# A change to a kernel

A Trainium2 kernel in raw Bass. Each change is traced through the code before it is run; then its result is given, and at the end why.

## The inputs

From the reference program:

~~~python
D_MODEL = 1024
BATCH = 1
SEQ = 512
DEPTH = 2
N_MIXERS = 3
HEAD_DIM = 64
DIFF_HEADS = D_MODEL // (2 * HEAD_DIM)
ATTN_QBLOCK = 128
DIL_HEADS = D_MODEL // HEAD_DIM
DIL_PATTERNS = ((128, 1), (512, 4), (2048, 16))
DIL_QBLOCK = 64
RWKV_HEADS = D_MODEL // HEAD_DIM
DECAY_LORA = 64
AAA_LORA = 64
GATE_LORA = 128
MEM_LEN = 256
XATT_HEADS = 4
D_FF = 2816
CONV_WIDTH = 3
ALPHA = (2 * DEPTH) ** 0.25
BETA = (8 * DEPTH) ** -0.25
LN_EPS = 1e-5
GN_EPS = 64e-5
NEG_INF = -1e30
N_A = len(range(0, DEPTH, N_MIXERS))
N_B = len(range(1, DEPTH, N_MIXERS))
N_C = len(range(2, DEPTH, N_MIXERS))
DEPTH_2 = 1
CHUNK = 64
GLA_HEADS = 4
GLA_DK = 64
GLA_DV = 128
GLA_GATE_RANK = 16
GLA_TAU = 16.0
ATT_HEADS = 8
ATT_DH = 64
IDX_HEADS = 8
IDX_DH = 32
TOPK_MAX = 256
Q_BLOCK = CHUNK
REL_BUCKETS = 32
REL_MAX_DIST = 128
N_GROUPS = 4
EXPERTS_PER_GROUP = 8
N_EXPERTS = N_GROUPS * EXPERTS_PER_GROUP
EXPERT_TOPK = 2
D_EXPERT = 128
EPS = 1e-6
GLA_QK_W = GLA_HEADS * GLA_DK
def setup_inputs(seed=0):
    out = dict(first_inputs(seed))
    for name, value in second_inputs(seed + 1).items():
        if name != "x":
            out[name + "_2"] = value
    return out
def setup_inputs(seed=0):
    import zlib
    import numpy as np
    out = dict(_drawn_inputs(seed))
    spreads = {}
    factors = {'diff_lambda': 5.7,
     'diff_subln': 3.174,
     'ffn_conv_b': 3.189,
     'g_gla_2': 10.674,
     'g_q_2': 8.0,
     'g_k_2': 8.0,
     'b_rg_2': 26.809,
     'b_re_2': 17.576,
     'rel_bias_2': 4.168,
     'g_ffn_2': 2.86}
    for name, (base, spread) in spreads.items():
        noise = np.random.default_rng([zlib.crc32(name.encode()), seed]).standard_normal(out[name].shape)
        drawn = base * np.exp(spread * noise) if base else spread * noise
        out[name] = jnp.asarray(drawn.astype(out[name].dtype))
    for name, factor in factors.items():
        out[name] = (out[name] * factor).astype(out[name].dtype)
    return out
~~~

## The kernel

This version passes the check below. Parts that the changes do not touch are left out, as marked.

~~~python
import math
from contextlib import ExitStack
import numpy as np
import concourse.bass as bass
from concourse import mybir
F32 = mybir.dt.float32
F32R = mybir.dt.float32r
ALU = mybir.AluOpType
ACT = mybir.ActivationFunctionType
AX_X = mybir.AxisListType.X
P = 128
T = 512
TT = T // P
D = 1024
KC = D // P
# ... lines 16 to 18 left out
UC = 256
# ... lines 20 to 39 left out
class Lin:
    def __init__(self, base, step=0, reg=None):
        self.base, self.step, self.reg = base, step, reg
    def __add__(self, k):
        return Lin(self.base + k, self.step, self.reg)
    def __mul__(self, k):
        return Lin(self.base * k, self.step * k, self.reg)
    def half(self):
        assert self.step % 2 == 0
        return Lin(self.base // 2, self.step // 2, self.reg)
    @property
    def v(self):
        return self.base if self.reg is None or self.step == 0 else self.reg * self.step + self.base
    def at(self):
        return slice(self.base, self.base + 1) if self.reg is None or self.step == 0 else bass.ds(self.v, 1)
def tables():
# ... lines 56 to 76 left out
    large = 8 + sum((n >= b).astype(int) for b in (12, 16, 23, 32, 46, 64, 91))
# ... lines 78 to 82 left out
def program(nc, a, out):
    with ExitStack() as ctx:
# ... lines 85 to 87 left out
        def sem(name):
            return ctx.enter_context(nc.semaphore(name))
        X = at("X", 0, [P, KC, T])
# ... lines 91 to 105 left out
        acc_q = at("acc_q", 205.75, [P, T])
# ... lines 107 to 170 left out
        s_z02 = at("s_z02", A0 + 54, [P, 2, T])
        gate_a = at("gate_a", A0 + 38, [P, KC, T])
        gate_b = at("gate_b", A0 + 14, [P, KC, T])
        gh = at("gh", 114, [P, TT, T], F32R)
        gl = at("gl", 122, [P, TT, T], F32R)
        sh = at("sh", 130, [P, TT, T], F32R)
        sl = at("sl", 138, [P, TT, T], F32R)
        s_z13 = (at("s_z13a", 136, [P, T]), at("s_z13b", 144, [P, T]))
        g_st = at("g_st", 130, [P, 2, 8, P])
        i_r = at("i_r", 142, [P, 2, T])
        ps = ctx.enter_context(nc.psum_tensor("ps", [P, 8, T], F32))
        flat = ps[:, :, :].rearrange("p b n -> p (b n)")
        scratch = nc.dram_tensor("cw_scratch", [EXPERTS, T], F32).ap()
        zscratch = nc.dram_tensor("z_scratch", [8, 1024], F32).ap()
        zcopies = nc.dram_tensor("z_copies", [8, P, 1024], F32).ap()
        negm = small[:, 0:16].rearrange("p (b n) -> p b n", b=2)
        sums = small[:, 16:32].rearrange("p (b n) -> p b n", b=2)
        rec = small[:, 32:48].rearrange("p (b n) -> p b n", b=2)
        mx = small[:, 48:64].rearrange("p (b n) -> p b n", b=2)
        neglam = small[:, 64:65]
        lam_s = small[:, 65:67]
        lam_e = small[:, 67:69]
        subln8 = small[:, 69:70]
        idle = small[:, 120:121]
        eps_ln, eps_rms = small[:, 121:122], small[:, 122:123]
        m8 = small[:, 72:80]
        inv_slope = small[:, 112:120]
        wi_row = small[:, 80:112].rearrange("p (t n) -> p t n", t=TT)
        U_ATT = (0, 66)
        U_WO = (12, 102)
        U_MEM = (16, 106)
        U_MQ = (24, 114)
        U_MO = (28, 118)
        U_FF = (32, 122)
        U_QI, U_SM, U_QA, U_KA, U_VA, U_RA, U_QB, U_KB, U_VB, U_GA, U_GB, U_BR, U_OUT, U_RT, U_EX = (
            156, 157, 158, 159, 160, 162, 164, 166, 168, 170, 174, 178, 186, 190, 191)
        UNITS = 239
        raw_in = [sem("raw_in0"), sem("raw_in1")]
        hi_done, lo_done = sem("hi_done"), sem("lo_done")
        chunk_done = sem("chunk_done")
        drained = [sem("drained0"), sem("drained1")]
        x_in = [sem(f"x_in{n}") for n in range(4)]
        const_in, p_in, m_in, lam_in, z_in, zs_out = (
            sem(n) for n in ("const_in", "p_in", "m_in", "lam_in", "z_in", "zs_out"))
        zc_out, mean_mm, keep_mm = sem("zc_out"), sem("mean_mm"), sem("keep_mm")
        par_s = sem("par_s")
        z_mm, z_cp = sem("z_mm"), sem("z_cp")
        lam_d, lam_x = sem("lam_d"), sem("lam_x")
        ones_set = sem("ones_set")
# ... lines 220 to 226 stand in the diff
            sem("d_" + n) for n in ("half", "tr", "ptr", "pv", "osb", "st", "ln", "on", "z"))
        ah_ready, al_ready = sem("ah_ready"), sem("al_ready")
        lbias_in = sem("lbias_in")
        l_qk, l_scored, l_negm, l_exp, l_rec, l_mix, l_tr, l_ptr, l_pv, l_ah, l_al = (
            sem("l_" + n) for n in ("qk", "scored", "negm", "exp", "rec", "mix", "tr", "ptr", "pv", "ah", "al"))
        mh_done, ml_done = sem("mh_done"), sem("ml_done")
        x_qk, x_max, x_negm, x_exp, x_rec, x_mix, x_tr, x_ptr, x_pv, x_ah, x_al = (
            sem("x_" + n) for n in ("qk", "max", "negm", "exp", "rec", "mix", "tr", "ptr", "pv", "ah", "al"))
        sm_done, wi_tr, wi_s, i_qk, i_relu, i_acc, i_max, i_cut, i_mask, i_edge = (
            sem(n) for n in ("sm_done", "wi_tr", "wi_s", "i_qk", "i_relu", "i_acc", "i_max", "i_cut",
                             "i_mask", "i_edge"))
        wa_in, g_z, g_abs, g_la, g_lat, g_tot, g_ex, g_kd, g_u, g_state, g_o, g_sq, g_st_mm, g_ln, g_n, g_y, \
            g_hh, g_ll = (sem(n) for n in ("wa_in", "g_z", "g_abs", "g_la", "g_lat", "g_tot", "g_ex", "g_kd", "g_u",
                                           "g_state", "g_o", "g_sq", "g_st_mm", "g_ln", "g_n", "g_y", "g_hh",
                                           "g_ll"))
        q_sq, q_mm, q_ln, q_n = (sem("q_" + n) for n in ("sq", "mm", "ln", "n"))
        sz_in = [sem("sz_in0"), sem("sz_in1")]
        gated = sem("gated")
        s_bm, s_qk, s_scored, s_negm, s_exp, s_rec, s_mix, s_tr, s_ptr, s_pv, s_hh, s_ll = (
            sem("s_" + n) for n in ("bm", "qk", "scored", "negm", "exp", "rec", "mix", "tr", "ptr", "pv", "hh", "ll"))
        b_sum = sem("b_sum")
        rt_cp = sem("rt_cp")
        rb_in, r_step, r_act, cw_tr, cw_cp, cw_out = (sem(n) for n in ("rb_in", "r_step", "r_act", "cw_tr", "cw_cp",
                                                                      "cw_out"))
        mw_in = [sem("mw_in0"), sem("mw_in1")]
# ... lines 252 to 258 stand in the diff
            first = 6 + 9 * (pg // 2) + 4 * (pg % 2) + j
            if pg < DIL_H // 2 - 1 and j < 3:
                return [(Lin(U_ATT[1] + first), pg + 1, j, None)]
            if pg >= DIL_H // 2 - 2:
                return []
            group = pg // 2 + 1
            if pg % 2 == 0:
                return [(Lin(U_ATT[1] + first), None, 0, group)]
            return [(Lin(U_ATT[1] + first + k), None, k + 1, group) for k in range(2)]
        def dil_first():
            return ([(Lin(U_ATT[1] + p), 0, p, None) for p in range(3)]
                    + [(Lin(U_ATT[1] + 3 + p), None, p, 0) for p in range(3)])
        DIFF_ITEMS = DIFF_H * TT
        def diff_units(n):
            g, k = n // 8, n % 8
            if g == 3:
                return []
            return [(Lin(3 * (g + 1) + q // 4), q // 4, q % 4) for q in range(3 * k // 2, 3 * (k + 1) // 2)]
        def l_e(n, hd):
            return l_e01[:, 2 * (n % 3) + hd] if n % 3 < 2 else l_e2[:, hd]
        SHARED_STEPS = 4 * TT
        def s_e(n, hd):
            return s_e012[:, n % 4, hd] if n % 4 < 3 else s_e3[:, hd]
        def s_z(p, hd):
            return s_z13[hd][:] if p % 2 else s_z02[:, hd]
        def i_m(i, a, b):
            row = P * (i * (i + 1) // 2)
            return i_mask_of[:, row + a:row + b]
        DIL_TAIL = DIL_H // 2 * TT - 6
        def flip_bank(n, turn):
            return (3, 0, 1)[turn] if n >= DIL_TAIL else 3
        DIL_STEPS = [(pg, j) for pg in range(DIL_H // 2) for j in range(TT)]
        def slot_of(u):
            assert u.step % 2 == 0
            return u.base % 2
        def emptied(eng, u):
            eng.wait_ge(drained[slot_of(u)], (u.half() * 2 + 2).v)
        def over(eng, u0, n, body, peel=2):
            peel = min(peel, n)
            for k in range(peel):
                body(Lin(u0 + k), Lin(k))
            pairs = (n - peel) // 2
            if pairs > 1:
                with eng.Fori(0, pairs) as i:
                    for k in range(peel, peel + 2):
                        body(Lin(u0 + k, 2, i), Lin(k, 2, i))
            else:
                for k in range(peel, peel + 2 * pairs):
                    body(Lin(u0 + k), Lin(k))
# ... lines 308 to 311 left out
        def _(sp):
# ... lines 313 to 330 left out
            for n in range(4):
                sp.dma_start(X[:, 2 * n:2 * n + 2, :], a["x"][:, 2 * n:2 * n + 2, :]).then_inc(x_in[n], 16)
# ... lines 333 to 344 left out
            def after_attention(layer, w_o):
# ... lines 346 to 355 left out
                u0, f0 = U_FF[layer], 0
# ... lines 357 to 384 left out
            square(Lin(U_QI), w_in, C_QI)
# ... lines 386 to 414 left out
            for k in range(4):
                square(Lin(U_GA + k), w_in, C_GA + k * UC)
# ... lines 417 to 431 left out
            w_up = a["w_up_2"][0].rearrange("e (k p) n -> p (e k) n", p=P)
            w_down = a["w_down_2"][0].rearrange("e p n -> p e n")
            def expert_weights(u, e):
                load(u, (lambda s: raw[:, s, :, 0:P], w_gate[:, bass.ds((e * KC).v, KC), :]),
                     (lambda s: raw[:, s, :, P:UC], w_up[:, bass.ds((e * KC).v, KC), :]))
            def combine_weights(e):
                b = e.base % 2
                if e.base >= 2:
                    sp.wait_ge(m_y, (e + -1).v)
                sp.dma_start(m_w[:, b, :], scratch[e.at(), :].to_broadcast([P, T])).then_inc(mw_in[b], 16)
            for part in range(EXPERTS // PART_EXPERTS):
                u0, e0 = U_EX + part * (PART_EXPERTS + 4), part * PART_EXPERTS
                def expert(u, k):
                    expert_weights(u, k + e0)
                    combine_weights(k + e0)
                if part == 0:
                    expert_weights(Lin(u0), Lin(0))
                    expert_weights(Lin(u0 + 1), Lin(1))
                    sp.wait_ge(xh_ready, KC * 8 + 1)
                    sp.dma_start(m_rb[:, 0:EXPERTS], a["b_re_2"].to_broadcast([P, EXPERTS])).then_inc(rb_in, 16)
                    sp.dma_start(m_rb[:, EXPERTS:36], a["b_rg_2"].to_broadcast([P, GROUPS])).then_inc(rb_in, 16)
                    expert_weights(Lin(u0 + 2), Lin(2))
                    expert_weights(Lin(u0 + 3), Lin(3))
                    sp.wait_ge(cw_out, 16)
                    for k in range(4):
                        combine_weights(Lin(k))
                    over(sp, u0 + 4, PART_EXPERTS - 4, lambda u, k: expert(u, k + 4), peel=0)
                else:
                    over(sp, u0, PART_EXPERTS, expert)
                h = PART_EXPERTS // 2
                over(sp, u0 + PART_EXPERTS, 4, lambda u, k: load(
                    u, (lambda s: raw[:, s, 0:h, :], w_down[:, e0:e0 + h, bass.ds((k * UC).v, UC)]),
                    (lambda s: raw[:, s, h:KC, :], w_down[:, e0 + h:e0 + 2 * h, bass.ds((k * UC).v, UC)])))
            for k in range(4):
                u = UNITS - 4 + k
                sp.wait_ge(drained[u % 2], u // 2 * 2 + 2)
                sp.dma_start(out[:, 2 * k:2 * k + 2, :], X[:, 2 * k:2 * k + 2, :]).then_inc(o_out, 16)
            sp.wait_ge(o_out, 64)
        @block.gpsimd
        def _(pool):
            def low(u, n=UC):
                s = slot_of(u)
                pool.wait_ge(hi_done, (u + 1).v)
                pool.tensor_tensor(wl[:, s, 0:4, 0:n], raw[:, s, 0:4, 0:n], wh[:, s, 0:4, 0:n].bitcast(F32),
                                   ALU.subtract)
                pool.tensor_tensor(wl[:, s, 4:8, 0:n], raw[:, s, 4:8, 0:n], wh[:, s, 4:8, 0:n].bitcast(F32),
                                   ALU.subtract).then_inc(lo_done, 1)
            def lows(first, last, n=UC):
                assert (last - first) % 2 == 0 and first % 2 == 0
# ... lines 481 to 487 stand in the diff
                if i == 0:
                    pool.wait_ge(sz_in[p % 2], 32 * (p // 2) + 32)
                if n == 0:
                    pool.wait_ge(i_mask, TT)
                    pool.wait_ge(g_ll, TT)
                for hd in range(2):
                    if n >= 4:
                        pool.wait_ge(s_tr, 2 * (n - 4) + hd + 1)
                    pool.tensor_tensor(s_e(n, hd)[:, 0:w], s_z(p, hd)[:, z0:z0 + w], i_m(i, 0, w), ALU.add
                                       ).then_inc(s_bm, 1)
                if n >= 5 and n % 4 == 1:
                    low(Lin(U_GA + 2 + n // 4 - 1))
            low(Lin(U_GB + 1))
            lows(U_GB + 2, U_BR)
            lows(U_BR, U_OUT, P)
            lows(U_OUT, UNITS - 1)
            low(Lin(UNITS - 1))
        @block.scalar
        def _(act):
            def high(u, n=UC):
                s = slot_of(u)
                if u.step == 0 and u.base >= UNITS:
                    return
                act.wait_ge(raw_in[s], (u.half() * 32 + 32).v)
                if u.base >= 2:
                    act.wait_ge(chunk_done, (u * 2 + -2).v)
                act.activation(wh[:, s, :, 0:n], raw[:, s, :, 0:n], ACT.Copy).then_inc(hi_done, 1)
            def bank(j):
                return ps[:, j]
            def done(u, j):
                act.wait_ge(chunk_done, (u * 2 + (j + 1)).v)
            def copy_half(u, j, dst, func=ACT.Copy, scale=1.0):
                done(u, j)
                act.activation(dst(j), bank(j), func, scale=scale).then_inc(drained[slot_of(u)], 1)
            def copy_out(u, dst, func=ACT.Copy, scale=1.0):
                copy_half(u, 0, dst, func, scale)
                high(u + 2)
                copy_half(u, 1, dst, func, scale)
            def exp_and_ln():
                act.preload_act_table_set("natural_log_exp_and_others")
            exp_and_ln()
            for c in range(KC):
                act.wait_ge(x_in[c // 2], 16)
                act.activation(xh[:, c], X[:, c], ACT.Copy).then_inc(xh_ready, 1)
                if c == 1:
                    high(Lin(0))
            high(Lin(1))
            act.wait_ge(lam_d, 4)
            act.activation(lam_e, lam_s, ACT.Exp).then_inc(lam_x, 1)
            act.wait_ge(p_in, 16)
            act.activation(subln8, par[:, 0, R_SUBLN:R_SUBLN + 1], ACT.Copy, scale=1 - LAMBDA_INIT).then_inc(par_s, 1)
            def bias_line():
                act.wait_ge(z_mm, 2)
                for j in range(2):
                    act.activation(zline[:, j * T:(j + 1) * T], ps[0:8, 5 + j], ACT.Copy).then_inc(z_cp, 1)
# ... lines 543 to 556 left out
            def diff_copy(n):
# ... lines 558 to 561 left out
                act.activation(d_pt[:, h % 2, :, i * P:(i + 1) * P],
                               ps[:, 6 + n % 2].rearrange("p (k q) -> p k q", k=TT), ACT.Copy).then_inc(d_ptr, 1)
            def diff_head(h, stage):
                if stage == 0:
# ... lines 566 to 568 left out
                    act.activation(d_o[:], ps[:, 2], ACT.Copy).then_inc(d_osb, 1)
# ... lines 570 to 572 left out
                elif stage == 1:
# ... lines 574 to 577 left out
                else:
                    act.wait_ge(d_on, h + 1)
                    act.activation(ps[:, 3], t2[:, 0], ACT.Copy, scale=subln8).then_inc(d_z, 1)
                    act.wait_ge(d_z, h + 1)
                    act.activation(ah[:, h], ps[:, 3], ACT.Copy).then_inc(ah_ready, 1)
# ... lines 583 to 615 left out
                    high(u + 2)
                    copy_half(u, 1, lambda j: l_k[:, pg % 2, p])
                else:
                    done(u, 1)
                    high(u + 2)
            def dil_exp(n, hd):
                m = n % 2
                act.wait_ge(l_negm, 2 * n + hd + 1)
                act.activation(l_e(n, hd), l_e(n, hd), ACT.Exp, bias=negm[:, hd, m:m + 1],
                               scale=0.125 * SLOPES[2 * (n // TT) + hd], accum_out=sums[:, hd, m:m + 1]
                               ).then_inc(l_exp, 1)
            def dil_copy(n, turn):
                act.wait_ge(l_tr, 3 * n + turn + 1)
                if n >= 2:
                    act.wait_ge(l_pv, n - 1)
                act.activation(l_pt[:, n % 2, turn], ps[:, flip_bank(n, turn)], ACT.Copy).then_inc(l_ptr, 1)
            def dil_high(pg):
                act.wait_ge(l_pv, TT * pg + TT)
                act.activation(ah[:, pg], ps[:, 2], ACT.Copy).then_inc(l_ah, 1)
            def dil_step(n, units):
                if n >= TT + 2 and n % TT == 2:
                    dil_high(n // TT - 1)
                if n - 2 >= DIL_TAIL:
                    for turn in range(3):
                        dil_copy(n - 2, turn)
                        if turn < 2:
                            dil_exp(n, turn)
                    return
                dil_exp(n, 0)
                if n >= 2:
                    dil_copy(n - 2, 0)
                dil_exp(n, 1)
                if n >= 2:
                    dil_copy(n - 2, 1)
                for k, (u, pg, p, group) in enumerate(units):
                    if k == 0 and group is None:
                        copy_half(u, 0, lambda j: l_q[:, pg % 2, p], scale=inv_slope[:, pg:pg + 1])
                    if k == 0 and n >= 2:
                        dil_copy(n - 2, 2)
                    done(u, 1)
                    high(u + 2)
                    if group is None:
                        copy_half(u, 1, lambda j: l_k[:, pg % 2, p])
                if not units:
                    dil_copy(n - 2, 2)
            def norm(n, g_row, b_row=None, keep=False, memory=None):
                event, on_act = NORM_AT[n]
                if b_row is not None:
                    act.wait_ge(mean_mm, n + 1)
# ... lines 665 to 670 stand in the diff
                    if n == 6:
                        act.wait_ge(keep_mm, KC)
                    else:
                        act.wait_ge(stat_mm, n)
                    act.activation(rstd[:], ps[:, SQUARE], ACT.Ln, bias=eps_rms).then_inc(ln_act, 1)
                act.wait_ge(ln_act, on_act - 1)
                act.activation(ps[:, RSTD], rstd[:], ACT.Exp, scale=-0.5).then_inc(ln_act, 1)
                for c in range(KC):
                    act.wait_ge(nrm, KC * n + c + 1)
                    z = X[:, c] if keep else ps[:, 2 + c % 2]
                    by_class = z.rearrange("p (j u) -> p u j", j=TT) if n == 2 else z
                    as_u_j = (lambda x: x.rearrange("p (u j) -> p u j", j=TT)) if n == 2 else (lambda x: x)
                    if not keep and c >= 2:
                        act.wait_ge(xl_ready, KC * event + c - 1)
                    if b_row is None:
                        act.activation(z, t2[:, c % 2], ACT.Copy, scale=par[:, 0, g_row + c:g_row + c + 1]
                                       ).then_inc(z_ready, 1)
                    else:
                        act.activation(by_class, as_u_j(t2[:, c % 2]), ACT.Identity,
                                       scale=par[:, 0, g_row + c:g_row + c + 1],
                                       bias=par[:, 0, b_row + c:b_row + c + 1]).then_inc(z_ready, 1)
                    act.wait_ge(z_ready, KC * n + c + 1)
                    if keep:
                        if c >= 2:
                            act.wait_ge(keep_mm, c - 1)
                        act.activation(zz[:, c % 2], z, ACT.Square).then_inc(sq_done, 1)
                    else:
                        act.activation(xh[:, c], z, ACT.Copy).then_inc(xh_ready, 1)
                    if memory is not None and c in (1, 4, 7):
                        memory((c + 2) // 3)
            def squares(u, k, n):
                for j in range(2):
                    square_one(u, k, n, j)
            def square_one(u, k, n, j):
                c = k * 2 + j
                act.wait_ge(drained[slot_of(u)], (u.half() * 2 + (j + 1)).v)
                act.wait_ge(acc_q_done, (c + KC * min(n, 6)).v)
                act.activation(t2[:, j:j + 1], X[:, c.at(), :], ACT.Square).then_inc(sq_done, 1)
            def residual(u0, n):
                def body(u, k):
                    square_one(u, k, n, 0)
                    done(u, 1)
                    high(u + 2)
                    square_one(u, k, n, 1)
                for k in range(3):
                    body(Lin(u0 + k), Lin(k))
                squares(Lin(u0 + 3), Lin(3), n)
                done(Lin(u0 + 3), 1)
                high(Lin(u0 + 5))
# ... lines 720 to 722 left out
            def memory(layer):
                for b in range(4):
                    act.wait_ge(m_in, 16 * layer + 16)
                    act.activation(mh[:, 2 * b:2 * b + 2, :], memory_in[:, 2 * b:2 * b + 2, :], ACT.Copy
                                   ).then_inc(mh_done, 1)
            def after_attention(layer):
# ... lines 729 to 744 left out
                def memory_unit(k):
                    u = Lin(u0 + k)
                    if k < 4:
                        done(u, 0)
                        act.activation(x_k[:, 2 * k], bank(0)[:, 0:M], ACT.Copy).then_inc(drained[slot_of(u)], 1)
                    done(u, 1)
                    high(u + 2)
                    if k < 4:
                        act.activation(x_k[:, 2 * k + 1], bank(1)[:, 0:M], ACT.Copy).then_inc(drained[slot_of(u)], 1)
# ... lines 754 to 756 left out
                def queries(u, k):
                    for j in range(2):
# ... lines 759 to 761 left out
                        act.activation(x_q[:, (k * 2 + j).at(), :], ps[:, j:j + 1],
                                       ACT.Copy).then_inc(drained[slot_of(u)], 1)
                over(act, U_MQ[layer], 4, queries)
                for i in range(TT + 2):
# ... lines 766 to 775 left out
                    if i >= 2:
# ... lines 777 to 779 left out
                        act.activation(x_pt[:, :, (i - 2) * P:(i - 1) * P],
                                       flat[:, s:s + 1024].rearrange("p (k q) -> p k q", k=8), ACT.Copy
                                       ).then_inc(x_ptr, 1)
                for c in range(KC):
                    act.wait_ge(x_pv, KC * layer + c + 1)
                    act.activation(ah[:, c], ps[:, 4 + c % 4], ACT.Copy).then_inc(x_ah, 1)
                residual(U_MO[layer], n0 + 1)
                norm(n0 + 1, R_LNG + 8 * (n0 + 1), R_LNB + 8 * (n0 + 1))
                u0, f0 = U_FF[layer], 0
                for part, width in enumerate(HIDDEN_PARTS):
                    def hidden(u, k):
# ... lines 791 to 800 left out
                        act.activation(ah[:, k.at(), :], f_y[:, b:b + 1], ACT.Copy).then_inc(f_hh, 1)
# ... lines 802 to 816 left out
            for n in range(len(DIL_STEPS) - 2, len(DIL_STEPS)):
                for turn in range(3):
                    dil_copy(n, turn)
# ... lines 820 to 822 left out
            def unit(u, dst, func=ACT.Copy, scale=1.0):
# ... lines 824 to 826 left out
            unit(U_QI, lambda j: i_q[:, j])
            s = U_SM % 2
            done(Lin(U_SM), 0)
            act.activation(sm_t[0:80, :], ps[0:80, 0, :], ACT.Copy).then_inc(sm_done, 1)
            done(Lin(U_SM), 1)
            high(Lin(U_SM + 2))
            act.activation(i_k[:], ps[:, 1], ACT.Copy).then_inc(drained[s], 1)
            act.sem_inc(drained[s], 1)
            act.wait_ge(wi_tr, 1)
            act.activation(wi_row, ps[:, 4, 0:32].rearrange("p (t n) -> p t n", t=TT), ACT.Copy, scale=1 / 16
# ... lines 837 to 846 left out
            for k in range(2):
                u = Lin(U_VA + k)
                for j in range(2):
# ... lines 850 to 852 left out
                    act.activation(g_v[:, 2 * j:2 * j + 2, k * UC:(k + 1) * UC],
                                   bank(j).rearrange("p (t n) -> p t n", t=2), ACT.Copy
# ... lines 855 to 876 left out
            def gla_squares(h):
# ... lines 878 to 880 left out
                act.activation(zz[:, h % 2], ps[:, 4 + h], ACT.Copy).then_inc(g_sq, 1)
# ... lines 882 to 891 left out
            def gla_high(h):
                act.wait_ge(g_y, h + 1)
                act.activation(gh[:, h], zz[:, h % 2], ACT.Copy).then_inc(g_hh, 1)
# ... lines 895 to 906 left out
            def shared_values(k, j):
                u = Lin(U_VB + k)
                done(u, j)
                act.activation(s_v[:, 2 * j:2 * j + 2, k * UC:(k + 1) * UC],
                               bank(2 * k + j).rearrange("p (t n) -> p t n", t=2), ACT.Copy
# ... lines 912 to 938 left out
            def shared_copy(n, hd):
# ... lines 940 to 943 left out
                act.activation(s_pt[:, hd, 0:w], ps[:, 6 + hd, 0:w], ACT.Copy).then_inc(s_ptr, 1)
            def gate_raw(u, k, j):
# ... lines 946 to 948 left out
                act.activation(gate_a[:, 2 * k + j], bank(j), ACT.Copy).then_inc(drained[slot_of(u)], 1)
# ... lines 950 to 955 left out
            for n in range(SHARED_STEPS + 2):
# ... lines 957 to 961 left out
                if n >= TT + 2 and n % TT == 2:
                    p = n // TT - 1
                    act.wait_ge(s_pv, TT * p + TT)
                    act.activation(sh[:, p], ps[:, 2 + p % 2], ACT.Copy).then_inc(s_hh, 1)
                if n < SHARED_STEPS and n % 2:
                    gate_raw(Lin(U_GA + n // 4), n // 4, n % 4 // 2)
            act.wait_ge(s_pv, SHARED_STEPS)
            act.activation(sh[:, 3], ps[:, 3], ACT.Copy).then_inc(s_hh, 1)
            for k in range(4):
                gate(Lin(U_GB + k), k)
                for j in range(2):
                    act.wait_ge(drained[(U_GA + k) % 2], (U_GA + k) // 2 * 2 + j + 1)
                    act.activation(gate_a[:, 2 * k + j], gate_a[:, 2 * k + j], ACT.Sigmoid).then_inc(gated, 1)
            def branch(u, k, n=P):
# ... lines 976 to 978 left out
                act.activation(xh[:, k.at(), :], zz[:, k.base % 2:k.base % 2 + 1, :], ACT.Copy).then_inc(xh_ready, 1)
# ... lines 980 to 987 left out
            act.activation(rt_t[:], ps[0:36, 0, :], ACT.Copy).then_inc(rt_cp, 1)
# ... lines 989 to 994 left out
            def expert(u, e):
# ... lines 996 to 1001 left out
                act.activation(ah[:, Lin(e.base % 8, e.step, e.reg).at(), :], f_y[:, b:b + 1], ACT.Copy).then_inc(m_hh, 1)
            for part in range(EXPERTS // PART_EXPERTS):
                u0, e0 = U_EX + part * (PART_EXPERTS + 4), part * PART_EXPERTS
                if part == 0:
# ... lines 1006 to 1012 left out
                    act.activation(m_cwt[:], ps[0:EXPERTS, 4, :], ACT.Copy).then_inc(cw_cp, 1)
                    act.wait_ge(cw_cp, 1)
                    act.dma_start(scratch, m_cwt[:]).then_inc(cw_out, 16)
                    for k in range(2):
                        act.wait_ge(m_y, k + 1)
                        act.activation(ah[:, k], f_y[:, k], ACT.Copy).then_inc(m_hh, 1)
# ... lines 1019 to 1023 left out
        def _(dve):
# ... lines 1025 to 1028 left out
            def own(sem_, value):
                dve.wait_ge(sem_, value.v if isinstance(value, Lin) else value)
# ... lines 1031 to 1033 left out
            for c in range(KC):
                dve.wait_ge(xh_ready, c + 1)
                dve.tensor_tensor(xl[:, c], X[:, c], xh[:, c].bitcast(F32), ALU.subtract).then_inc(xl_ready, 1)
# ... lines 1037 to 1043 left out
            dve.tensor_tensor(neglam, lam_e[:, 1:2], lam_e[:, 0:1], ALU.subtract).then_inc(lam_d, 1)
            own(lam_d, 5)
            dve.tensor_scalar(neglam, neglam, LAMBDA_INIT, None, ALU.subtract).then_inc(lam_d, 1)
# ... lines 1047 to 1077 left out
            def diff_step(n):
# ... lines 1079 to 1090 left out
                if n >= 10 and (n - 10) % TT == 0:
                    h = (n - 10) // TT
                    dve.wait_ge(ah_ready, h + 1)
                    dve.tensor_tensor(al[:, h], ps[:, 3], ah[:, h].bitcast(F32), ALU.subtract).then_inc(al_ready, 1)
# ... lines 1095 to 1124 left out
            def dil_low(pg):
                dve.wait_ge(l_ah, pg + 1)
                dve.tensor_tensor(al[:, pg], ps[:, 2], ah[:, pg].bitcast(F32), ALU.subtract).then_inc(l_al, 1)
# ... lines 1128 to 1132 left out
                if n >= 1:
                    for hd in range(2):
                        dil_scale(n - 1, hd)
                for u, pg, p, group in units:
                    if group is not None:
                        dil_values(u, p, group)
            def by_class(x):
                return x.rearrange("p c (u j) -> p c j u", j=TT)
            def classes(x):
                return x.rearrange("p c (j u) -> p c j u", j=TT)
            def scale_input(c, r):
                x_hi, x_lo, out = xh[:, c.at(), :].bitcast(F32), xl[:, c.at(), :].bitcast(F32), X[:, c.at(), :]
                if r == 3:
                    x_hi, x_lo, out = classes(x_hi), classes(x_lo), by_class(out)
                dve.tensor_scalar(out, x_hi, ALPHA, None, ALU.mult).then_inc(scaled, 1)
                own(scaled, c * 2 + (2 * KC * r + 1))
                dve.scalar_tensor_tensor(out=out, in0=x_lo, scalar=ALPHA, in1=out, op0=ALU.mult, op1=ALU.add
                                         ).then_inc(scaled, 1)
            def update(u, k, r=None, n=None):
                s = slot_of(u)
                if r is not None:
                    for j in range(2):
                        scale_input(k * 2 + j, r)
                for j in range(2):
                    c = k * 2 + j
                    xc, psum = X[:, c.at(), :], ps[:, j:j + 1]
                    if r is not None:
                        own(scaled, c * 2 + (2 * KC * r + 2))
                    done(u, j)
                    if r == 3:
                        dve.tensor_tensor(by_class(xc), by_class(xc), classes(psum), ALU.add).then_inc(drained[s], 1)
                    else:
                        dve.tensor_tensor(xc, xc, psum, ALU.add).then_inc(drained[s], 1)
                    if n is not None and c.base < KC - 1:
                        last = c.base == KC - 2
                        if n < 6:
                            own(drained[s], u.half() * 2 + (j + 1))
                            own(acc_s_done, c + (KC * n + 1))
                            dve.tensor_tensor(acc_s[:, 0] if last else ps[:, 2], ps[:, 2], X[:, c.base], ALU.add
                                              ).then_inc(acc_s_done, 1)
                        dve.wait_ge(sq_done, (c + (KC * n + 1)).v)
                        own(acc_q_done, c + (KC * min(n, 6) + 1))
                        dve.tensor_tensor(acc_q[:] if last else ps[:, 3], ps[:, 3], t2[:, j], ALU.add
                                          ).then_inc(acc_q_done, 1)
            def clear_sums():
                dve.memset(ps[:, 2], 0.0).then_inc(acc_s_done, 1)
                dve.memset(ps[:, 3], 0.0).then_inc(acc_q_done, 1)
            def norm(n, rms=False, keep=False):
                event, on_act = NORM_AT[n]
# ... lines 1182 to 1202 stand in the diff
                    e = c - 1
                    if e >= 0 and not keep:
                        dve.wait_ge(xh_ready, KC * event + e + 1)
                        dve.tensor_tensor(xl[:, e], ps[:, 2 + e % 2], xh[:, e].bitcast(F32), ALU.subtract
                                          ).then_inc(xl_ready, 1)
            def after_attention(layer):
                n0 = 3 * layer
                u0 = U_WO[layer]
                own((al_ready, l_al)[layer], KC)
                clear_sums()
                for k in range(2):
                    update(Lin(u0 + k), Lin(k), n0, n0)
                for b in range(4):
                    dve.wait_ge(mh_done, 4 * layer + b + 1)
                    dve.tensor_tensor(ml[:, 2 * b:2 * b + 2, :], memory_in[:, 2 * b:2 * b + 2, :],
                                      mh[:, 2 * b:2 * b + 2, :].bitcast(F32), ALU.subtract).then_inc(ml_done, 1)
                for k in range(2, 4):
                    update(Lin(u0 + k), Lin(k), n0, n0)
                norm(n0)
                for k in range(4):
                    u = Lin(U_MEM[layer] + 4 + k)
                    for j in range(2):
                        done(u, j)
                        dve.tensor_copy(x_v[:, j, k * UC:(k + 1) * UC], bank(j)[:, 0:UC]
                                        ).then_inc(drained[slot_of(u)], 1)
                for i in range(TT + 1):
                    if i < TT:
                        n = TT * layer + i
                        dve.wait_ge(x_qk, n + 1)
                        s = 2048 + 1024 * (i % 2)
                        if n >= 2:
                            dve.wait_ge(x_exp, 4 * (n - 1))
                        dve.tensor_reduce(mx[:, i % 2, 0:4], flat[:, s:s + 1024].rearrange("p (h k) -> p h k", h=4),
                                          AX_X, ALU.max).then_inc(x_max, 1)
                        own(x_max, n + 1)
                        dve.tensor_scalar(negm[:, i % 2, 0:4], mx[:, i % 2, 0:4], -1 / 16, None, ALU.mult
                                          ).then_inc(x_negm, 1)
                    if i >= 1:
                        n = TT * layer + i - 1
                        b = (i - 1) % 2
                        dve.wait_ge(x_exp, 4 * n + 4)
                        dve.reciprocal(rec[:, b, 0:4], sums[:, b, 0:4]).then_inc(x_rec, 1)
                        own(x_rec, n + 1)
                        for h in range(4):
                            dve.tensor_scalar(x_e[:, b, h * M:(h + 1) * M], x_e[:, b, h * M:(h + 1) * M],
                                              rec[:, b, h:h + 1], None, ALU.mult).then_inc(x_mix, 1)
                for c in range(KC):
                    dve.wait_ge(x_ah, KC * layer + c + 1)
                    dve.tensor_tensor(al[:, c], ps[:, 4 + c % 4], ah[:, c].bitcast(F32), ALU.subtract).then_inc(x_al, 1)
# ... lines 1252 to 1254 left out
                u0, f0 = U_FF[layer], 0
                for part, width in enumerate(HIDDEN_PARTS):
                    def hidden(u, k):
# ... lines 1258 to 1272 left out
                        dve.tensor_tensor(al[:, k.at(), :], f_y[:, b:b + 1], ah[:, k.at(), :].bitcast(F32), ALU.subtract
# ... lines 1274 to 1291 left out
            norm(6, rms=True)
# ... lines 1293 to 1325 left out
            for j in range(2):
                dve.wait_ge(g_abs, 5 + j)
                dve.scalar_tensor_tensor(out=g_a[:, 2 * j:2 * j + 2, :], in0=ps[:, 4 + j].rearrange("p (t n) -> p t n", t=2),
                                         scalar=0.0, in1=g_d[:, 2 * j:2 * j + 2, :], op0=ALU.min, op1=ALU.subtract
# ... lines 1330 to 1353 left out
            def gla_low(h):
                dve.wait_ge(g_hh, h + 1)
                dve.tensor_tensor(gl[:, h], zz[:, h % 2], gh[:, h].bitcast(F32), ALU.subtract).then_inc(g_ll, 1)
            for first in (0, 2):
                for h in (first, first + 1):
                    gla_scale(h)
                gla_low(first)
                gla_low(first + 1)
# ... lines 1362 to 1383 left out
            def shared_low(p):
                dve.wait_ge(s_hh, p + 1)
                dve.tensor_tensor(sl[:, p], ps[:, 2 + p % 2], sh[:, p].bitcast(F32), ALU.subtract).then_inc(s_ll, 1)
# ... lines 1387 to 1395 left out
            def branch(u, k):
# ... lines 1397 to 1406 left out
                dve.tensor_tensor(xl[:, k.at(), :], zz[:, b:b + 1], xh[:, k.at(), :].bitcast(F32), ALU.subtract
# ... lines 1408 to 1411 left out
            norm(7, rms=True)
# ... lines 1413 to 1422 left out
            def first_of(value, hot, best, low, n, at_step):
# ... lines 1424 to 1432 left out
                dve.tensor_reduce(low, hot, AX_X, ALU.min).then_inc(r_step, 1)
                own(r_step, at_step + 4)
                dve.tensor_tensor(hot, hot, over_last(low, n), ALU.is_equal).then_inc(r_step, 1)
# ... lines 1436 to 1438 left out
            dve.tensor_tensor(m_oh[:, 1], groups, over_last(m_g[:, 0], GROUPS), ALU.subtract).then_inc(r_step, 1)
# ... lines 1440 to 1450 left out
            dve.tensor_tensor(m_g[:, 6], m_g[:, 5], m_g[:, 4], ALU.subtract).then_inc(r_step, 1)
# ... lines 1452 to 1483 left out
            def expert_low(e):
# ... lines 1485 to 1487 left out
                dve.tensor_tensor(al[:, k.at(), :], f_y[:, b:b + 1], ah[:, k.at(), :].bitcast(F32), ALU.subtract
# ... lines 1489 to 1507 left out
        def _(pe):
# ... lines 1509 to 1517 left out
            def triple(dst, stat_h, stat_l, mov_h, mov_l, first, last):
                pe.matmul(dst, stat_h, mov_h, start=first, stop=False)
# ... lines 1520 to 1644 left out
            def dil_flip(n, turn):
                if turn < 2:
                    pe.wait_ge(l_mix, 2 * n + turn + 1)
                if n == DIL_TAIL and turn == 1:
                    emptied(pe, Lin(U_WO[1] - 1))
                    emptied(pe, Lin(U_WO[1] - 2))
                if n >= DIL_TAIL:
                    pe.wait_ge(l_ptr, 3 * n + (turn - 2 if turn else 0))
                elif 3 * n + turn >= 1:
                    pe.wait_ge(l_ptr, 3 * n + turn)
                for k in range(TT):
                    hd, k0 = (turn, k) if turn < 2 else (k // 2, TT + k % 2)
                    tr = flip(ps[:, flip_bank(n, turn), k * P:(k + 1) * P], l_e(n, hd)[:, k0 * P:(k0 + 1) * P])
# ... lines 1658 to 1686 left out
            def dilated(ready):
# ... lines 1688 to 1696 left out
                for n in range(len(DIL_STEPS) - 2, len(DIL_STEPS)):
                    for turn in range(3):
                        dil_flip(n, turn)
                    dil_mix(n)
            def stats(n):
                last = (U_WO, U_MO, (U_FF[0] + 30, U_FF[1] + 30))[n % 3][n // 3] + 3
                pe.wait_ge(acc_s_done, KC * n + KC)
                pe.matmul(ps[:, MEAN], mean_d, acc_s[:, 0], start=True, stop=False)
                pe.wait_ge(acc_q_done, KC * n + KC)
                pe.matmul(ps[:, SQUARE], mean_d, acc_q[:], start=True, stop=False)
                pe.wait_ge(drained[last % 2], last // 2 * 2 + 2)
                pe.matmul(ps[:, MEAN], mean_d, X[:, KC - 1], start=False, stop=True).then_inc(mean_mm, 1)
                pe.wait_ge(sq_done, KC * n + KC)
                pe.matmul(ps[:, SQUARE], mean_d, t2[:, 1], start=False, stop=True).then_inc(stat_mm, 1)
            def after_attention(layer):
# ... lines 1712 to 1724 left out
                first = split_ready(n0 + 1)
                over(pe, U_MQ[layer], 4, lambda u, k: columns(u, xh, xl, ready=first if k.base == 0 else None))
# ... lines 1727 to 1760 left out
                u0, f0 = U_FF[layer], FF // P * layer
                for part, width in enumerate(HIDDEN_PARTS):
                    first = split_ready(n0 + 2) if part == 0 else None
                    over(pe, u0, width, lambda u, k: columns(u, xh, xl, ready=first if k.base == 0 else None))
# ... lines 1765 to 1773 left out
            def square_stats():
                pe.wait_ge(acc_q_done, KC * 6 + KC)
                pe.matmul(ps[:, SQUARE], mean_d, acc_q[:], start=True, stop=False)
                pe.wait_ge(sq_done, KC * 7 + KC)
                pe.matmul(ps[:, SQUARE], mean_d, t2[:, 1], start=False, stop=True).then_inc(stat_mm, 1)
# ... lines 1779 to 1782 left out
            columns(Lin(U_QI), xh, xl, ready=split_ready(6))
# ... lines 1784 to 1892 left out
            for n in range(SHARED_STEPS + 2):
# ... lines 1894 to 1898 left out
                if n < SHARED_STEPS:
                    quarter(Lin(U_GA + n // 4), None, n % 4)
# ... lines 1901 to 1919 left out
            first = split_ready(MIXED)
            over(pe, U_OUT, 4, lambda u, k: columns(u, xh, xl, ready=first if k.base == 0 else None))
# ... lines 1922 to 1980 left out
~~~

## The check

Each version is built for the chip and then run in the instruction-level simulator with its race detector on. The run must end, and the outputs must be finite and agree with the reference within bounds. A version can fail by a data race, a semaphore race, a deadlock, NaN or inf, wrong values, a read of memory that it has not written, or a refusal by the build. The simulator fills memory that was never written with NaN and refuses most reads of bytes that still belong to an earlier tile.

## Change 1, to the kernel above

~~~diff
--- before.py
+++ after.py
@@ -220,7 +220,7 @@
         xh_ready, xl_ready = sem("xh_ready"), sem("xl_ready")
         scaled, sq_done, acc_s_done, acc_q_done = sem("scaled"), sem("sq_done"), sem("acc_s_done"), sem("acc_q_done")
         stat_mm, ln_act, ln_dve = sem("stat_mm"), sem("ln_act"), sem("ln_dve")
-        cent, nrm, z_ready = sem("cent"), sem("nrm"), sem("z_ready")
+        cent, nrm, z_ready, far_cent = sem("cent"), sem("nrm"), sem("z_ready"), sem("far_cent")
         dbias_in = sem("dbias_in")
         d_qk, d_scored, d_negm, d_exp, d_rec, d_mix = (sem("d_" + n) for n in ("qk", "scored", "negm", "exp", "rec", "mix"))
         d_half, d_tr, d_ptr, d_pv, d_osb, d_st, d_ln, d_on, d_z = (
@@ -252,7 +252,9 @@
         m_y, m_hh, m_hl = sem("m_y"), sem("m_hh"), sem("m_hl")
         o_out = sem("o_out")
         f_cd, f_left, f_gd, f_hh, f_hl = (sem("f_" + n) for n in ("c", "left", "g", "hh", "hl"))
-        NORM_AT = [(n + 1, 3 * n + 3) for n in range(6)] + [(6, 20), (8, 22)]
+        NORM_AT = [(n + 1, 3 * n + 3 + (0, 1, 2, 2, 3, 4)[n]) for n in range(6)] + [(6, 24), (8, 26)]
+        SHARED_CENTRE = (1, 2, 4, 5)
+        OWN_CHUNKS = 2
         MEAN, SQUARE, VAR, RSTD = 4, 5, 6, 7
         MIXED = 7
         def dil_units(pg, j):
@@ -481,7 +483,18 @@
                 with pool.Fori(0, (last - first) // 2) as i:
                     low(Lin(first, 2, i), n)
                     low(Lin(first + 1, 2, i), n)
-            lows(0, U_GA + 2)
+            def centre(n):
+                pool.wait_ge(ln_act, NORM_AT[n][1] - 2)
+                for c in range(OWN_CHUNKS, KC):
+                    pool.tensor_tensor(X[:, c], X[:, c], acc_q[:], ALU.subtract).then_inc(far_cent, 1)
+            first = 0
+            for n, u in zip(SHARED_CENTRE, (U_FF[0], U_ATT[1], U_FF[1], U_QI)):
+                lows(first, u)
+                low(Lin(u))
+                centre(n)
+                low(Lin(u + 1))
+                first = u + 2
+            lows(first, U_GA + 2)
             for n in range(SHARED_STEPS):
                 p, i = n // TT, n % TT
                 w, z0 = P * (i + 1), ZC - P * i
@@ -665,6 +678,9 @@
                     act.activation(mean[:], ps[:, MEAN], ACT.Square).then_inc(ln_act, 1)
                     if memory is not None:
                         memory(0)
+                    if n in SHARED_CENTRE:
+                        act.wait_ge(stat_mm, n + 1)
+                        act.activation(acc_q[:], ps[:, MEAN], ACT.Copy).then_inc(ln_act, 1)
                     act.wait_ge(ln_dve, 2 * n + 2)
                     act.activation(rstd[:], acc_s[:, 0], ACT.Ln).then_inc(ln_act, 1)
                 else:
@@ -1182,21 +1198,27 @@
                 def centre(c):
                     dve.tensor_tensor(X[:, c], X[:, c], ps[:, MEAN], ALU.subtract).then_inc(cent, 1)
                 if not rms:
-                    dve.wait_ge(ln_act, on_act - 2)
+                    dve.wait_ge(ln_act, on_act - (3 if n in SHARED_CENTRE else 2))
                     dve.wait_ge(stat_mm, n + 1)
                     dve.scalar_tensor_tensor(out=ps[:, VAR], in0=mean[:], scalar=-1.0, in1=ps[:, SQUARE],
                                              op0=ALU.mult, op1=ALU.add).then_inc(ln_dve, 1)
                     own(ln_dve, 2 * n + 1)
                     dve.tensor_scalar(acc_s[:, 0], ps[:, VAR], 0.0, LN_EPS, ALU.max, ALU.add).then_inc(ln_dve, 1)
-                    for c in range(4):
+                    for c in range(OWN_CHUNKS if n in SHARED_CENTRE else 4):
                         centre(c)
                 dve.wait_ge(ln_act, on_act)
                 for c in range(KC + 1):
                     if c < KC:
-                        if not rms:
+                        if n in SHARED_CENTRE:
+                            turn = SHARED_CENTRE.index(n)
+                            if c < OWN_CHUNKS:
+                                own(cent, KC * n + c + 1 - turn * (KC - OWN_CHUNKS))
+                            else:
+                                dve.wait_ge(far_cent, turn * (KC - OWN_CHUNKS) + c - OWN_CHUNKS + 1)
+                        elif not rms:
                             if c >= 4:
                                 centre(c)
-                            own(cent, KC * n + c + 1)
+                            own(cent, KC * n + c + 1 - sum(k < n for k in SHARED_CENTRE) * (KC - OWN_CHUNKS))
                         if c >= 2:
                             dve.wait_ge(z_ready, KC * n + c - 1)
                         dve.tensor_tensor(t2[:, c % 2], X[:, c], ps[:, RSTD], ALU.mult).then_inc(nrm, 1)
~~~

### Trace

1. The hunks in order.
 - New semaphore `far_cent`.
 - `NORM_AT` second entries become 3, 6+1, 9+2, 12+2, 15+3, 18+4, then 24 and 26. New `SHARED_CENTRE = (1, 2, 4, 5)` and `OWN_CHUNKS = 2`.
 - Pool: `centre(n)` subtracts `acc_q` from `X[:, 2..7]`, placed between two `low` calls at units U_FF[0]=32, U_ATT[1]=66, U_FF[1]=122, U_QI=156.
 - Act norm: an extra copy of `ps[:, MEAN]` (bank 4) into `acc_q`, with one more `ln_act` increment.
 - DVE norm: wait values, the count of own centres, and waits on `far_cent`.

2. `ln_act` arithmetic. Per LayerNorm the act increments were three: Square of mean, Ln, Exp. With the copy there are four for n in {1,2,4,5}. Cumulative: n=0 gives 3; n=1, 7; n=2, 11; n=3, 14; n=4, 18; n=5, 22; n=6 (Ln, Exp) 24; n=7, 26. The formula gives 3, 6+1=7, 9+2=11, 12+2=14, 15+3=18, 18+4=22, 24, 26. All agree.

3. Waits against these. For n=1, values run 4 (Square), 5 (copy), 6 (Ln), 7 (Exp). DVE waits `on_act - 3` = 4, the Square. Pool waits `NORM_AT[n][1] - 2` = 5, the copy. Act's Exp waits `on_act - 1` = 6, the Ln. For n=3 DVE waits 14-2 = 12, the Square, as 11 preceded. For n=5: Square 19, copy 20, Ln 21, Exp 22; Pool waits 20, DVE 19. Increments come from one engine in order, so the values identify their producers.

4. Is `acc_q` free when act overwrites it? `acc_q` is read by PE in `stats(n)`: `pe.matmul(ps[:, SQUARE], mean_d, acc_q[:], start=True, stop=False)`. The last matmul of that group increments `stat_mm`. Act waits `stat_mm, n + 1`, and the Trainium skill's TensorE page says matmuls start and complete in program order, so the earlier read is finished. The DVE write of `acc_q` is ordered before that matmul by `acc_q_done`. The Square of mean waits `mean_mm`, which follows the MEAN group's stop.

5. Bank collision on bank 4: act reads `ps[:, MEAN]` in the copy while DVE may touch it. DVE now waits `ln_act >= 4` (Square only), then reads SQUARE (bank 5), writes VAR (bank 6), reads VAR, then `centre(0)` reads `ps[:, MEAN]`. Could act's copy still be reading bank 4 then? Both engines start after `stat_mm >= n + 1`. DVE's first VAR instruction, an own wait, and the second VAR instruction precede `centre(0)`; act's copy needs `ln_act` past nothing more than `stat_mm`. No semaphore orders the copy before `centre(0)`: DVE's next wait on `ln_act` is `on_act`, which stands after the own-centre loop. The PSUM page says every pairing of two engines on one bank and quadrant collides, ScalarE read with VectorE read included. So an order by semaphore is absent between the two.

6. Does it matter to this check? Two reads are not a data race in memory terms, but a bank conflict is among the failures if the checker counts it. Compare an existing pair: in the passing code, act's Square reads bank 4 and DVE waits `on_act - 2` for it before `centre`. That wait also covers the RAW on `mean[:]`, needed for VAR, so it does not settle whether read-read is policed. Timing: both are released at `stat_mm`; the copy, 512 fp32 columns, takes about (172+512)/1.2 = 570 ns by the VectorE page's table, and the two DVE instructions about (120+512)/0.96 = 658 ns each, or about 1.3 µs. The copy would be done before `centre(0)` in simulated time, unless act starts late. Is act late? For n=1 and 4 `memory` is not passed in the printed `norm(n0 + 1, ...)`; the call for n=2 and 5 is left out. `memory(0)` stands before the `stat_mm` wait, but there too act could be delayed only if it is passed. The race is thus a read against a read, and on modelled timing the two do not overlap.

7. Pool's X access. `centre(n)` writes X chunks 2..7 after the copy, which follows `stat_mm >= n+1`. Who else touches X? PE reads `X[:, KC - 1]` in `stats`, before `stat_mm`. Act's Square reads of X fed `sq_done`, which precede `stat_mm` through `sq_done >= KC*n + KC`. DVE's updates of X precede: `drained` of the last unit for chunk 7, the `acc_q_done` chain for the others. The DVE adds of `X[:, c.base]` into `acc_s` are ordered by `acc_s_done` before the first matmul. Pool waits on `ln_act`, which act raises after waiting `stat_mm`, so the chain is transitive. DVE's own centres touch chunks 0 and 1 only. DVE reads chunks 2..7 after `far_cent`.

8. `far_cent` values: turn 0, c=2 gives 0+0+1 = 1, c=7 gives 6; turn 3, c=7 gives 18+6 = 24. Pool posts six per turn in order, 24 in all. The Trainium skill says Pool's cores are not barriered between instructions, but the increment fires on completion by all eight, and each increment is waited by cumulative value. Could instruction c+1 complete before c? Each core runs them in order, so completion is ordered.

9. `cent` values. Own counts: n=0: 8; n=1: 2; n=2: 2; n=3: 8; n=4, 5: 2. Start totals 0, 8, 10, 12, 20, 22. For n=1, c=0: 8+1-0 = 9, right. n=2, turn 1: 16+1-6 = 11, right. n=3: 24+c+1-12 = 13+c, right. n=4, turn 2: 32+1-12 = 21. n=5, turn 3: 40+1-18 = 23. All match. In n=3, chunks 0..3 are centred first, reaching 16, and c=4 gives 17.

10. Reuse of `acc_q` after Pool reads it. Next DVE write of `acc_q` is the last add of n+1, long after; DVE waited `far_cent` for all six, so WAR closes. For n=5 the next is n=6 (`min(n, 6)`), same closure. Other names aliasing 205.75 KiB are on omitted lines; the buffer would be live from the copy until Pool's last read, all within the norm.

11. Deadlock test of Pool's position. `low(U)` needs `hi_done >= U+1`. For n=1, u=32: act's residual(U_MO[0]=28) calls `high(u+2)` for 28..30, giving 30, 31, 32, then `high(Lin(u0 + 5))` = 33, so both 32 and 33 are raised before the norm. `high(33)` waits `chunk_done >= 64`, i.e. unit 31 done. Nothing there needs Pool's `low(33)`. Pool runs `low(32)`, then `centre(1)`, then `low(33)`. Does PE need `low(33)` before the stats of n=1? Unit 33 is consumed after the norm. `low(32)` needs no norm output. For n=2, units just before are 62..65 (U_FF+30..33), so 66 and 67 are the next two; same shape, n=5: 152..155, then 156, 157. n=4: 118..121, then 122.

12. `lows(first, u)` parity: 0→32, 34→66, 68→122, 124→156, 158→172; all even counts and even starts, satisfying the assert. Each uses default width UC, as the earlier single loop did. The slot reuse of `raw` is unchanged: `load` is released on omitted waits, and delaying `low(33)` only delays the load of 35, which the norm does not need. The DMA of unit 34 may follow `low(32)`.

13. Pool operands: `X` and `acc_q` are SBUF fp32, legal for Pool, both starting at partition 0. The mean is copied by act since Pool cannot read PSUM. Precision is fp32 throughout. A semaphore more is used; the printed names come to about 150 by a rough count, below the 256 on the core, of which some are reserved.

14. Remaining risk weighed: act's copy and DVE's `centre(0)` both read bank 4 without an order, and DVE's VAR write is in bank 6, away from it. The riskiest new access, Pool's in-place write of X chunks 2..7, is closed by `pool.wait_ge(ln_act, NORM_AT[n][1] - 2)`. The unordered pair is read-read, and by the cycle table the copy ends well before the second DVE instruction does. The forecast is a pass, with a bank conflict as the leading alternative.

Verdict before the run: it passes the check (chance of passing: 72 in 100).

### Result

The version failed with a data race.

~~~text
PsumBankConflict: PSUM bank conflict (core 0): DVE READ(ps) and the earlier Activation READ(ps) both use PSUM bank 4, partitions 0-31, and nothing orders them: the earlier instruction is Activation instruction #292 and engine DVE is only synchronized with Activation instructions through #291.
Prior Instruction I-2184 : ACT Activation wait:S[stat_mm]>=2 out=[dt.float32@acc_q_64_set:[[512, 128], [1, 512]]] in=[dt.float32@ps_set+2048:[[4096, 128], [1, 512]], 0, 1, 0] func=ActivationFunctionType.Copy  update:S[ln_act]++1
Current Instruction I-6024 : DVE TensorTensor out=[dt.float32@X_49_set:[[4096, 128], [1, 512]]] in=[dt.float32@X_49_set:[[4096, 128], [1, 512]], dt.float32@ps_set+2048:[[4096, 128], [1, 512]]] op=AluOpType.subtract  update:S[cent]++1
~~~

## Trying a fix

Step 5 found this: Activation #292, the `acc_q` copy, and DVE's `centre` subtract both read bank 4, while DVE is synchronized only through #291. DVE must see `ln_act >= on_act - 2` before its own centres; waiting there keeps VAR alongside the copy.

~~~diff
--- before.py
+++ after.py
@@ -1205,4 +1205,5 @@
                     own(ln_dve, 2 * n + 1)
                     dve.tensor_scalar(acc_s[:, 0], ps[:, VAR], 0.0, LN_EPS, ALU.max, ALU.add).then_inc(ln_dve, 1)
+                    dve.wait_ge(ln_act, on_act - 2)
                     for c in range(OWN_CHUNKS if n in SHARED_CENTRE else 4):
                         centre(c)
~~~

For n in 1, 2, 4 and 5, `on_act - 2` is the copy's increment; for 0 and 3 it is the Square's, already waited for. The copy needs only `stat_mm`, so no cycle forms, and the Ln increment follows the counted ones on the same engine. Bank 4 is then ordered. What remains is a second fault hidden so far, in Pool's access to `X` or `acc_q` or in omitted lines; the counts printed agree, so a pass is likely. Chance of passing: 87 in 100.

The patched version passed the check.

The run confirms that ordering the copy before DVE's own centres suffices for this check; the patched version was not run on a chip. It cures the fault. It gives up any overlap of chunks 0 and 1's centring with the copy, and for n = 0 and 3 the wait is redundant. "The copy needs only `stat_mm`" is false: on Act the Square and its `mean_mm` wait come first.

## Why change 1 failed

By the Trainium skill's PSUM page, two engines' accesses to one bank and quadrant must be ordered, reads against reads included. Before the change the Square was the printed ScalarE read of bank 4 in `norm`, and DVE's wait for it covered the centring. The change adds the copy as a second such read, while DVE's wait before its own centres still counts only the Square. By that page an overlap on a chip raises `PSUM_COLLISION` and mostly gives colliding readers wrong data; whether these two would overlap is not run.

The trace in hindsight. Step 6 went wrong. Step 5 had found the exact pair and stated that "No semaphore orders the copy before `centre(0)`". Step 6 then set it aside with "on modelled timing the two do not overlap", and step 14 rested the forecast on the cycle table again.

The division is right: about 570 ns for the copy against about 658 ns for each of two DVE instructions. It assumed that both engines start together at `stat_mm`, and that a duration can stand in for a wait. The printed code makes neither promise: the copy sits behind Act's own queue, and no wait of DVE before `centre(0)` depends on the copy's increment.

Step 6 also called the pair "not a data race in memory terms" and left open whether read against read is policed. The result reports this bank conflict as a data race, which the check's list of failures names, and the PSUM page cited in step 5 lists ScalarE reads with VectorE reads among the collisions. Step 5 and the counts of step 3 (copy 5, DVE wait 4) were enough to make a bank conflict the forecast.

Step 10 also names the wrong norm: after n = 5 the next adds into `acc_q` are those of n = 7. `min(n, 6)` only adjusts their count, as `square_stats` shows by waiting for `acc_q_done` at `KC * 6 + KC` beside `sq_done` at `KC * 7 + KC`. These adds still come after DVE's waits on `far_cent`, so the step's conclusion stands.

The recounts of `NORM_AT`, `far_cent` and `cent` in steps 2, 8 and 9 hold, and the patched version, which keeps all three, passes.

To carry over. When a change adds an engine's read of a PSUM bank and leaves another engine's wait short of it, check that some semaphore value orders that read against the other engine's next access to the same quadrants of the bank, even if both only read; estimated durations are not an order.
